# A change to a kernel

A Trainium2 kernel in raw Bass. Each change is traced through the code before it is run; then its result is given, and at the end why.

## The inputs

From the reference program:

~~~python
D_MODEL = 2048
BATCH = 1
SEQ = 256
DEPTH = 1
CHUNK = 64
D_MIX = D_MODEL
D_LRU = D_MIX // 2
D_POOL = D_MIX - D_LRU
LRU_HEADS = 16
LRU_HEAD_DIM = D_LRU // LRU_HEADS
CONV_WIDTH = 4
LRU_C = 8.0
POOL_WINDOWS = (2, 4, 8, 16)
POOL_GROUPS = len(POOL_WINDOWS)
POOL_GROUP_DIM = D_POOL // POOL_GROUPS
D_FF = ((8 * D_MODEL + 3 * 256 - 1) // (3 * 256)) * 256
N_MOD = 6
EPS = 1e-6
RET_HEADS = 4
RET_HEAD_DIM = 256
RET_WIDTH = RET_HEADS * RET_HEAD_DIM
RET_CHUNK = 128
RET_ROPE_THETA = 10000.0
MOBA_HEADS = 8
MOBA_HEAD_DIM = 128
MOBA_WIDTH = MOBA_HEADS * MOBA_HEAD_DIM
MOBA_BLOCK = 256
MOBA_TOPK = 3
MOBA_Q_CHUNK = 64
ROPE_THETA = 500000.0
ROT_DIM = MOBA_HEAD_DIM // 4
D_FF_2 = 5632
CONV_WIDTH_2 = 3
IN_SIZES = (RET_WIDTH, RET_WIDTH, RET_WIDTH, RET_WIDTH,
            MOBA_WIDTH, MOBA_WIDTH, MOBA_WIDTH,
            D_MODEL, D_MODEL)
IN_TOTAL = sum(IN_SIZES)
_drawn_inputs = setup_inputs
def setup_inputs(seed=0):
    out = dict(first_inputs(seed))
    for name, value in second_inputs(seed + 1).items():
        if name != "x":
            out[name + "_2"] = value
    return out
def setup_inputs(seed=0):
    import zlib
    import numpy as np
    out = dict(_drawn_inputs(seed))
    spreads = {}
    factors = {'g_norm_mix': 3.073,
     'b_conv': 3.804,
     'b_rg_a': 8.0,
     'b_rg_i': 8.0,
     'g_norm_ffn': 3.075,
     'ret_norm_w_2': 3.356,
     'conv_b_2': 8.0}
    for name, (base, spread) in spreads.items():
        noise = np.random.default_rng([zlib.crc32(name.encode()), seed]).standard_normal(out[name].shape)
        drawn = base * np.exp(spread * noise) if base else spread * noise
        out[name] = __import__('jax').numpy.asarray(drawn.astype(out[name].dtype))
    for name, factor in factors.items():
        out[name] = (out[name] * factor).astype(out[name].dtype)
    return out
~~~

## The kernel

This version passes the check below. Parts that the changes do not touch are left out, as marked.

~~~python
from contextlib import ExitStack
import concourse.bass as bass
import concourse.mybir as mybir
import numpy as np
F32 = mybir.dt.float32
F32R = mybir.dt.float32r
ACT = mybir.ActivationFunctionType
ALU = mybir.AluOpType
AX = mybir.AxisListType
P = 128
T = 256
D = 2048
DB = D // P
SLAB = 256
CHUNKS = 4
# ... lines 16 to 27 left out
N_MOD = 6
# ... lines 29 to 34 left out
IN_SLABS = (2 * D_LRU + D_LRU) // SLAB
OUT_SLABS = D // SLAB
IN2_SLABS = (4 * 1024 + 3 * 1024 + 2 * D) // SLAB
ADA_COLS = 1024
ADA_PARTS = N_MOD * D // ADA_COLS
ADA_FIRST = ADA_PARTS - 1
RIDE_PARTS = range(ADA_FIRST, ADA_PARTS)
ADA_ORDER = (2, 0, 3, 1, 4, 5, 8, 6, 9, 7, 10, 11)
PIECES = DB // 2
EARLY = 2
EARLY_RING = 4
LATE_SLOTS = (0, 1, 4, 5)
HALF_SLABS = 8
HALF_CHUNKS = 2 * HALF_SLABS
TENSOR_PARTS = 6
TENSOR_LAST = 6
TENSOR_PIECES = TENSOR_PARTS * PIECES + TENSOR_LAST
SUMS = [(n, k) for n in range(TENSOR_PARTS, ADA_PARTS) for k in range(2 * TENSOR_LAST if n == TENSOR_PARTS else 0, DB)]
# ... lines 53 to 59 left out
    at = [1, 1, 3, 3, 5, 5, 6, 6, 8, 8, 10, 10, 12, 12, 13, 13]
    at += [FOURS[r // 4] for r in range(TENSOR_PIECES - 4 * PIECES)]
    return at
RIDE_AT = _rides()
# ... lines 64 to 66 left out
LAST_RIDE = {n: RIDE_AT[min(PIECES * (n - EARLY + 1), len(RIDE_AT)) - 1] for n in range(EARLY, TENSOR_PARTS + 1)}
# ... lines 68 to 101 left out
def build(nc, dram, out):
    ctx = ExitStack()
    def at(name, shape, offset, dt=F32):
        return nc.alloc_sbuf_tensor_at(name, shape, dt, offset=offset)
    top = 16512
    def place(size):
        nonlocal top
        where, top = top, top + size
        return where
    raw = at("raw", [P, RAW, KT, SLAB], place(RAW * KT * SLAB * 4))
    split = at("split", [P, RING, KT, 2, SLAB], place(RING * KT * 2 * SLAB * 4), F32R)
    H_AT = place(DB * 2 * T * 4)
    h_s = at("h_s", [P, DB, 2, T], H_AT, F32R)
    MID = place(DB * 2 * T * 4)
    x_t = at("x_t", [P, DB, T], place(DB * T * 4))
    low = at("low", [P, 2, 2, T], place(2 * 2 * T * 4))
    val_at = place(2 * 2 * T * 4)
    val = at("val", [P, 2, 2, T], val_at)
    val4 = at("val4", [P, 4, T], val_at)
    par = at("par", [P, N_PARAMS], place(N_PARAMS * 4))
    mod = at("mod", [P, N_MOD * DB], place(N_MOD * DB * 4))
    ident = at("ident", [P, P], place(P * 4))
# ... lines 124 to 130 stand in the diff
    lam_p = at("lam_p", [P, LB], place(32))
    lam_8 = at("lam_8", [P, LB], place(32))
    lam_n8 = at("lam_n8", [P, LB], place(32))
    inv_n = at("inv_n", [P, 16], place(64))
    s_max = at("s_max", [P, 2], place(32))
    s_neg = at("s_neg", [P, 2], place(32))
    s_sum = at("s_sum", [P, 2], place(32))
    s_inv = at("s_inv", [P, 2], place(32))
    SSQ = place(2048)
    ssq = at("ssq", [P, 2, T], SSQ)
    RSTD = place(1024)
    rstd = at("rstd", [P, T], RSTD)
    diag = at("diag", [P, 2, P], RSTD)
    F = place(0)
# ... lines 145 to 153 left out
    g_r = at("g_r", [P, LB, T], MID + 24576)
    sig_m = at("sig_m", [P, DB, T], MID + 16384)
    WPAD = 16
# ... lines 157 to 163 stand in the diff
    part_f = at("part_f", [P, FFN_GROUPS[0], 2, 2, T], MID)
    down_0 = at("down_0", [P, DB, T], F + 24576)
    w_pool = at("w_pool_sb", [P, 4, 2, 256], MID + 8192)
    PAD = CONV - 1
    xr_pad = at("xr_pad", [P, LB, PAD + T], F + 28672)
    lru_t = at("lru_t", [P, LB, T], F + 28672)
    xc = at("xc", [P, LB, T], F + 36960)
    pool_a = at("pool_a", [P, 2, WPAD + T], F + 45152 + 2176)
    pool_b = at("pool_b", [P, 2, WPAD + T], SSQ)
    qk_m = at("qk_m", [P, MOBA_HEADS, 2, T], F)
    o_m = at("o_m", [P, MOBA_HEADS, 2, T], F, F32R)
    v_m = at("v_m", [P, 2, 1024], F + 16384)
    sig_r = at("sig_r", [P, DB, T], F + 16384)
    rope_r = at("rope_r", [P, 2, T], F + 32768)
    rope_m = at("rope_m", [ROT, 2, T], F + 34816)
    decay = at("decay", [P, RET_HEADS, T], F + 36864)
    cmask = at("cmask", [P, 3 * P], F + 40960)
    prob = at("prob", [P, 2, 3 * P], F + 42496)
    prob_t = at("prob_t", [P, 3 * P], F + 45568)
    turned_m = at("turned_m", [ROT, 2, T], F + 42496)
    PAD_2 = CONV_2 - 1
    sq_gf = at("sq_gf", [P, 2, 2, T], F + 16384)
    ssq_gf = at("ssq_gf", [P, 2, T], F + 20480)
    rstd_h = at("rstd_h", [P, T], F + 47360)
    rstd_col = at("rstd_col", [P, 2], F + 48384)
# ... lines 189 to 192 left out
    def col(name, k=0, n=1):
        a = PARAMS[name][0] + k
        return par[:, a:a + n]
    ps = ctx.enter_context(nc.psum_tensor("ps", [P, 2, 2, 512], F32))
    pm = [ctx.enter_context(nc.psum_tensor(f"pm{k}", [P, 512], F32)) for k in range(4)]
# ... lines 198 to 215 left out
    def ada_sums(n):
        return acc_ada[:, n % 2, :]
# ... lines 218 to 221 left out
    def sem(name):
        return ctx.enter_context(nc.semaphore(name))
# ... lines 224 to 238 left out
    rows_ready = sem("rows_ready")
    add_loaded = [sem(f"add_loaded{k}") for k in range(OUT_ADD_RING)]
    ada_added = sem("ada_added")
    diag_ready = sem("diag_ready")
    rstd_spread = sem("rstd_spread")
    half_done = sem("half_done")
# ... lines 245 to 251 stand in the diff
    x_updated = sem("x_updated")
    ssq_added = sem("ssq_added")
    gf_squared = sem("gf_squared")
# ... lines 255 to 313 left out
    S_IN = 0
    S_OUT = S_IN + IN_SLABS
# ... lines 316 to 334 left out
    block = ctx.enter_context(nc.Block())
    @block.sync
    def _(sp):
        sp.dma_start(par[:, :], dram["params"]).then_inc(params_loaded, 16)
        def load(pair, c, src, kt=KT):
            if not (isinstance(pair, int) and pair == 0):
                sp.wait_ge(lo_ready, 2 * CHUNKS * pair + c - RAW + 1)
            sp.dma_start(raw[:, c, 0:kt, :].rearrange("p k n -> p (k n)"), src).then_inc(raw_loaded[c], 16)
# ... lines 343 to 345 left out
        def load_ada(slot, n, i):
            part = ADA_ORDER[n]
            src = dram["w_ada"][2 * i * P:2 * i * P + 2 * P, part * ADA_COLS:(part + 1) * ADA_COLS]
            sp.dma_start(ada_slot(slot), src.rearrange("(k p) n -> p k n", p=P)).then_inc(ada_loaded[slot], 16)
        for piece in range(EARLY * PIECES):
            if piece >= EARLY_RING:
                sp.wait_ge(ada_multiplied, piece - EARLY_RING + 1)
# ... lines 353 to 355 left out
        for G in range(2, DOWN_0 + CHUNKS * OUT_SLABS):
            for r, at in enumerate(LOAD_AT):
                if at == G:
                    piece = EARLY * PIECES + r
                    slot, _, free = ada_place(piece)
                    if free > 0:
                        sp.wait_ge(ada_multiplied, free)
# ... lines 363 to 365 left out
            if G == X_AGAIN:
                sp.wait_ge(ada_multiplied, TENSOR_PIECES - 2)
                sp.dma_start(x_t[:, :, :], dram["x_fm"].rearrange("(b p) t -> p b t", p=P)).then_inc(x_loaded, 16)
            for j, at in enumerate(ADD_AT):
                if at == G - RAW:
                    where, slot, _ = add_slot(j)
                    if j == 0:
                        sp.wait_ge(chunk_used, CHUNKS * S_OUT)
                    elif j == OUT_ADDS:
                        sp.wait_ge(ada_multiplied, TENSOR_PIECES)
                    if OUT_ADD_RING <= j < OUT_ADDS:
                        sp.wait_ge(ada_added, j - OUT_ADD_RING + 1)
                    elif j >= OUT_ADDS + FFN_ADD_RING:
                        sp.wait_ge(ada_added, j - FFN_ADD_RING + 1)
                    part, k = ADA_ORDER[SUMS[j][0]], SUMS[j][1]
                    src = dram["w_ada"][k * P:(k + 1) * P, part * ADA_COLS:(part + 1) * ADA_COLS] if part < ADA_FIRST \
                        else dram["w_ada_late"][k * P:(k + 1) * P, part - ADA_FIRST]
                    sp.dma_start(where, src).then_inc(add_loaded[slot], 16)
# ... lines 384 to 388 left out
            if S < S_OUT:
                src = dram["w_in"][S, c]
            elif S < S_FFN:
                src = dram["w_out"][S - S_OUT, c]
            elif G < DOWN_0:
                half, r = divmod(G - PASS, PASS_CHUNKS)
                e, c = divmod(r, 2) if half or r >= CHUNKS else (r % 2, r // 2)
                src = (dram["w_ffn_gate"], dram["w_ffn_up"])[e % 2][e // 2, 2 * half + c]
            else:
                src = dram["w_ffn_down0"][(G - DOWN_0) // CHUNKS, (G - DOWN_0) % CHUNKS]
# ... lines 399 to 421 left out
        for j, (at, n) in enumerate(OUT_BLOCKS):
# ... lines 423 to 427 left out
    def _(pool):
        pool.memset(ones[:, :], 1.0).then_inc(constants, 1)
# ... lines 430 to 445 left out
        pool.wait_ge(evacuated, S_FFN + 2 * (2 * FFN_GROUPS[0] + OUT_SLABS) + HALF_SLABS + FFN_HALF)
# ... lines 447 to 459 left out
    def _(pe):
# ... lines 461 to 471 left out
        def multiply(G, slot, s, acts, k0, kt, first, last, tok=False, ready=None):
            pe.wait_ge(lo_ready, G + 1)
            for k in range(kt):
# ... lines 475 to 484 left out
                for b in range(2):
                    if tok:
                        mm = pe.matmul(ps[:, s, b, 0:SLAB], acts[:, k0 + k, 1, b * P:(b + 1) * P],
                                       split[:, slot, k, 0, :], start=False, stop=stop)
                    else:
                        mm = pe.matmul(ps[:, s, b, 0:T], split[:, slot, k, 1, b * P:(b + 1) * P],
                                       acts[:, k0 + k, 0, :], start=False, stop=stop)
            mm.then_inc(chunk_used, 1)
# ... lines 493 to 498 stand in the diff
            if i == 0 and n >= 2:
                pe.wait_ge(mod_ready, n - 1)
            pe.wait_ge(ada_loaded[slot], 16 * times)
# ... lines 502 to 536 stand in the diff
                pe.wait_ge(gf_added, OUT_SLABS)
                pe.matmul(pm[1][:, T:2 * T], ones[:, :], ssq_gf[:, 0, :], start=True, stop=False)
                pe.matmul(pm[1][:, T:2 * T], ones[:, :], ssq_gf[:, 1, :], start=False, stop=True)
            pe.matmul(pm[1][:, 0:T], ones[:, :], ssq[:, 0, :], start=True, stop=False)
            pe.matmul(pm[1][:, 0:T], ones[:, :], ssq[:, 1, :], start=False, stop=True).then_inc(ssq_summed, 1)
        def closing(S, s, acts, kt, n, turn):
            pe.wait_ge(evacuated, evac_count_of(S) - 1)
            for c in range(CHUNKS):
# ... lines 545 to 549 left out
                for k, b in order:
                    weights, x = split[:, c, k, :, b * P:(b + 1) * P], acts[:, c * kt + k, :, :]
                    first, last = c == 0 and k == 0, c == CHUNKS - 1 and k == kt - 1
                    pe.matmul(ps[:, s, b, 0:T], weights[:, 0, :], x[:, 0, :], start=first, stop=False)
                    pe.matmul(ps[:, s, b, 0:T], weights[:, 0, :], x[:, 1, :], start=False, stop=False)
                    mm = pe.matmul(ps[:, s, b, 0:T], weights[:, 1, :], x[:, 0, :], start=False, stop=last)
                    if last and b == 0:
                        mm.then_inc(half_done, 1)
                mm.then_inc(chunk_used, 1)
# ... lines 559 to 562 left out
            for k in range(2):
                for b, tokens in halves:
                    pe.matmul(pm[1][:, b:b + 1], ssq[:, k, tokens], ones[:, 0:1], start=(k == 0 and b == 0), stop=False)
            pe.wait_ge(half_squared, turn + 1)
            for b, tokens in halves:
                pe.matmul(pm[1][:, b:b + 1], val[:, s, 0, tokens], ones[:, 0:1], start=False, stop=False)
            pe.wait_ge(squared, OUT_SLABS * (n + 1))
            for b, tokens in halves:
                mm = pe.matmul(pm[1][:, b:b + 1], val[:, s, 1, tokens], ones[:, 0:1], start=False, stop=(b == 1))
            mm.then_inc(ssq_summed, 1)
            for b, tokens in halves:
                pe.wait_ge(diag_ready, 2 * turn + b + 1)
                pe.matmul(pm[1][:, T + b * P:T + (b + 1) * P], ones[:, :], diag[:, b, :], start=True, stop=True)\
                  .then_inc(rstd_spread, 1)
        def normed(k, n=None):
            def guard(c):
                if n is not None and c == 2:
                    sum_squares(n)
                pe.wait_ge(h_ready, DB * k + KT * (c + 1))
# ... lines 582 to 594 stand in the diff
                pe.wait_ge(side_loaded, 16 * 4)
            if q >= 1:
                pe.wait_ge(gates_read, q)
            for b in range(2):
                blk = 2 * q + b
                pe.matmul(pm[b][:, 0:T], rg_a[:, blk, :], xc[:, blk, :], start=True, stop=True)
                mm = pe.matmul(pm[b][:, T:2 * T], rg_i[:, blk, :], xc[:, blk, :], start=True, stop=True)
            mm.then_inc(gates_mm, 1)
        def pool_product(g):
# ... lines 604 to 609 left out
            for b in range(2):
                for k in range(2):
                    mm = pe.matmul(pm[0][:, b * T:(b + 1) * T], w_pool[:, g, k, b * P:(b + 1) * P],
                                   pool_x[:, g, k, WPAD:], start=(k == 0), stop=(k == 1))
            mm.then_inc(pool_mm, 1)
        def half_slab(E, after=None):
            if E >= 2:
                pe.wait_ge(evacuated, E - 1)
            for c in range(2):
                k0 = KT * (2 * (E // HALF_SLABS) + c)
# ... lines 620 to 640 left out
        def half_pairs():
            first_pair(S_FFN)
            for e in range(2, 2 * FFN_HALF):
                pe.wait_ge(evacuated, S_FFN + HALF_SLABS + e - 1)
# ... lines 645 to 694 left out
        def moba_turn(h):
# ... lines 696 to 699 left out
            for j in range(3):
                mm = pe.transpose(pm[2][:, j * P:(j + 1) * P], prob[:, h % 2, j * P:(j + 1) * P], ident[:, :])
            mm.then_inc(turned, 1)
# ... lines 703 to 710 left out
        def ret_score(h):
# ... lines 712 to 716 left out
            for k in range(2):
                mm = pe.matmul(pm[0][:, T:3 * P], qk_r[:, h, 1, k, P:T], qk_r[:, h, 0, k, P:T],
                               start=(k == 0), stop=(k == 1))
            mm.then_inc(ret_scores, 1)
        def ret_out(h):
# ... lines 722 to 725 left out
            for e in range(2):
                c0 = h * RET_DIM + e * P
                pe.matmul(pm[1][:, e * T:(e + 1) * T], v_r[:, 0, c0:c0 + P], prob[:, h % 2, 0:T], start=True, stop=False)
                mm = pe.matmul(pm[1][:, e * T + P:(e + 1) * T], v_r[:, 1, c0:c0 + P], prob[:, h % 2, T:3 * P],
                               start=False, stop=True)
            mm.then_inc(ret_mm, 1)
        def ret_sum(h):
# ... lines 733 to 736 left out
            pe.matmul(pm[2][:, 0:T], ones[:, :], val[:, 0, 1, :], start=False, stop=True).then_inc(ret_summed, 1)
        for q in range(IN2_SLABS):
# ... lines 739 to 742 left out
            if q == 2:
                pe.wait_ge(rstd_ready, 1)
                pe.wait_ge(ident_loaded, 16)
                for b in range(2):
                    mm = pe.matmul(pm[3][:, b:b + 1], rstd_h[:, b * P:(b + 1) * P], ident[:, 0:1], start=True, stop=True)
                mm.then_inc(rstd_turned, 1)
# ... lines 749 to 760 left out
        with pe.Fori(0, OUT_SLABS) as m:
            for s, acts in ((0, o_r), (1, o_m)):
                pe.wait_ge(evacuated, m * 2 + HALF_SLABS + FFN_HALF + S_MERGE + s - 1)
# ... lines 764 to 774 left out
    @block.scalar
    def _(act):
        def convert(pair, s, c, kt=KT):
# ... lines 778 to 781 left out
            act.activation(split[:, c, 0:kt, 0, :], raw[:, CHUNKS * s + c, 0:kt, :], ACT.Copy).then_inc(hi_ready, 1)
        def copy_low(E, s, used):
# ... lines 784 to 786 left out
            act.activation(low[:, s, :, :], ps[:, s, :, T:2 * T], ACT.Copy).then_inc(low_copied, 1)
        offset = [HALF_SLABS]
        def turn(pair, s, mid=None, kt_next=KT, closes=False):
            for c in range(CHUNKS):
                if s == 0:
                    convert(pair, 1, c, kt_next)
                elif not (closes and c == CHUNKS - 1):
                    convert(pair + 1, 0, c, kt_next)
                if mid is not None:
                    mid(c)
# ... lines 797 to 811 stand in the diff
                k_h, dst, gains = pre
                for b in range(2 * j, 2 * j + 2):
                    act.activation(dst[:, b, 0, :], x_t[:, b, :], ACT.Copy, scale=gains[:, b:b + 1]).then_inc(norm_hi, 1)
                if k_h == 2:
                    for b in range(2):
                        sq = act.activation(sq_gf[:, j % 2, b, :], x_t[:, 2 * j + b, :], ACT.Square,
                                            scale=col("g_norm_final", 2 * j + b))
# ... lines 819 to 832 left out
        def norm_block(k, shift, b):
            act.wait_ge(norm_t, DB * k + b + 1)
            act.activation(h_s[:, b, 0, :], scaled(k, b), ACT.Identity,
                           bias=mod[:, shift * DB + b:shift * DB + b + 1]).then_inc(norm_hi, 1)
        act.wait_ge(params_loaded, 16)
        act.activation(c_act[:, :], col("c", 0, DB), ACT.Silu).then_inc(c_ready, 1)
# ... lines 839 to 841 left out
                act.wait_ge(ssq_added, j - 1)
            act.activation(val[:, j % 2, :, :], x_t[:, 2 * j:2 * j + 2, :], ACT.Square).then_inc(squared, 1)
# ... lines 844 to 852 stand in the diff
            norm_block(0, 0, b)
            if b in (5, 7):
                convert(0, 0, (b + 1) // 2 - (b > 1))
        def half_turn(E, mid=None):
            for c in range(2):
# ... lines 858 to 866 stand in the diff
                        norm_block(0, 0, b)
                if mid is not None:
                    mid(c)
            copy_low(E, E % 2, 2 * E + 2)
        for E in range(HALF_SLABS):
            half_turn(E)
        def sigmoids(q):
            act.wait_ge(gates_mm, q + 1)
            for b in range(2):
                blk = 2 * q + b
                act.activation(gate_r[:, blk, :], pm[b][:, 0:T], ACT.Sigmoid, bias=col("b_rg_a", blk))
                last = act.activation(gate_i[:, blk, :], pm[b][:, T:2 * T], ACT.Sigmoid, bias=col("b_rg_i", blk))
            last.then_inc(gates_read, 1)
        def lru_decay(half):
# ... lines 881 to 886 left out
            for blk in range(4 * half, 4 * half + 4):
                last = act.activation(gate_r[:, blk, :], gate_r[:, blk, :], ACT.Exp, scale=lam_8[:, blk:blk + 1])
# ... lines 889 to 896 stand in the diff
                    lru_decay(q - 6)
                if c == 0 and q in (8, 9):
# ... lines 899 to 909 left out
        def gelu(j):
            act.wait_ge(evacuated, HALF_SLABS + 8 + j + 1)
            act.activation(val[:, j % 2, :, :], val[:, j % 2, :, :], ACT.Gelu_apprx_tanh).then_inc(gelu_ready, 1)
        def y_high(j):
            act.wait_ge(y_full, j + 1)
            act.activation(mid_s[:, LB + 2 * j:LB + 2 * j + 2, 0, :], xc[:, 2 * j:2 * j + 2, :], ACT.Copy).then_inc(y_hi, 1)
        def pool_high(g):
# ... lines 917 to 919 left out
            for b in range(2):
                ins = act.activation(mid_s[:, 2 * g + b, 0, :], pm[0][:, b * T:(b + 1) * T], ACT.Copy,
                                     scale=col("ls_pool", 2 * g + b))
            ins.then_inc(pool_hi, 1)
        for q in range(IN_SLABS):
            if q < HALF_SLABS:
                half_turn(HALF_SLABS + q, first_mid(q))
# ... lines 927 to 930 left out
        act.activation(s_inv[:, :], inv_n[:, 0:2], ACT.Sqrt)
        for q in range(OUT_SLABS):
# ... lines 933 to 939 stand in the diff
        for b in range(LB):
            norm_block(1, 3, b)
        def half_pairs():
            for i in range(2 * PASS_CHUNKS):
                G, e = PASS + i, i // 2
# ... lines 945 to 951 stand in the diff
                        norm_block(1, 3, b)
                E = S_FFN + HALF_SLABS + e
# ... lines 954 to 956 left out
                if i in (2, 3):
                    copy_low(S_FFN + HALF_SLABS + i - 2, i - 2, G + 1)
                elif i >= CHUNKS and i % 2 == 1:
                    copy_low(E, e % 2, G + 1)
        def ffn(first, n_sq, pre=None):
            for g, gu, n, down, kt, pairs in groups(first):
                def hidden_pair(i, kt_next=KT, mid=None):
                    pair = i + gu // 2
                    def up_mid(c):
# ... lines 966 to 968 left out
                        elif c == 0:
# ... lines 970 to 1017 left out
        def moba_copy(h):
# ... lines 1019 to 1021 left out
            act.activation(prob_t[:, :], pm[2][:, 0:3 * P], ACT.Copy).then_inc(prob_copied, 1)
        def moba_high(h):
            act.wait_ge(moba_mm, h + 1)
            act.activation(o_m[:, h, 0, :], pm[3][:, 0:T], ACT.Copy).then_inc(moba_hi, 1)
# ... lines 1026 to 1032 left out
        def ret_high(h):
            act.wait_ge(ret_full, h + 1)
            act.activation(o_r[:, 2 * h:2 * h + 2, 0, :], val[:, 0, :, :], ACT.Copy).then_inc(ret_hi, 1)
# ... lines 1036 to 1052 left out
        for q in range(IN2_SLABS):
# ... lines 1054 to 1058 left out
            if q >= 28:
                k = q - 28
                sg, j = (sig_r, k) if k < 8 else (sig_m, k - 8)
                act.wait_ge(evacuated, HALF_SLABS + FFN_HALF + S_IN2 + q + 1)
                act.activation(sg[:, 2 * j:2 * j + 2, :], val[:, q % 2, :, :], ACT.Sigmoid).then_inc(act_done, 1)
        for m in range(OUT_SLABS):
# ... lines 1065 to 1074 left out
            act.activation(h_s[:, 2 * m:2 * m + 2, 0, :], val[:, 0, :, :], ACT.Copy).then_inc(merged_hi, 1)
# ... lines 1076 to 1082 left out
    def _(dve):
        steps = Steps()
        def own(ins):
            ins.then_inc(dve_step, 1)
            dve.wait_ge(dve_step, steps.next())
# ... lines 1088 to 1093 left out
        def evacuate(E, s, dst, scale=None, plus=None):
            dve.wait_ge(low_copied, E + 1 - unsplit[0])
            both = low[:, s, :, :]
            if plus is not None:
                own(dve.tensor_tensor(both, ps[:, s, :, 0:T], both, ALU.add))
                ins = dve.tensor_tensor(dst, both, plus, ALU.add)
            elif scale is None:
                ins = dve.tensor_tensor(dst, ps[:, s, :, 0:T], both, ALU.add)
            else:
                own(dve.tensor_tensor(both, ps[:, s, :, 0:T], both, ALU.add))
                if scale == "columns":
# ... lines 1105 to 1110 left out
        offset = [HALF_SLABS]
        def turn(pair, s, dst, mid=None, kt_next=KT, scale=None, plus=None):
# ... lines 1113 to 1116 left out
                    convert(pair + 1, 0, c, kt_next)
                if mid is not None:
                    mid(c)
# ... lines 1120 to 1129 stand in the diff
                    (n, k), sums = SUMS[j], ada_sums(SUMS[j][0])
                    piece, slot, times = add_slot(j)
# ... lines 1132 to 1160 stand in the diff
            dve.wait_ge(squared, OUT_SLABS * n + j + 1)
            if j == 0:
                dve.tensor_copy(ssq[:, :, :], val[:, 0, :, :]).then_inc(ssq_added, 1)
            else:
                dve.wait_ge(ssq_added, SSQ_BEFORE[n] + j)
                dve.tensor_tensor(ssq[:, :, :], ssq[:, :, :], val[:, j % 2, :, :], ALU.add).then_inc(ssq_added, 1)
        def closing_residual(n, s, gate, turn):
            for b in range(2):
                if b == 0:
                    dve.wait_ge(half_done, turn + 1)
                else:
                    dve.wait_ge(chunk_used, CHUNKS * (S_OUT + OUT_SLABS if n == 1 else S_END))
                xs = x_t[:, DB - 2 + b, :]
                if gate is None:
                    ins = dve.tensor_tensor(xs, ps[:, s, b, 0:T], xs, ALU.add)
                else:
                    ins = dve.scalar_tensor_tensor(out=xs, in0=ps[:, s, b, 0:T],
                                                   scalar=mod[:, gate * DB + DB - 2 + b:gate * DB + DB - 1 + b],
                                                   in1=xs, op0=ALU.mult, op1=ALU.add)
# ... lines 1180 to 1184 left out
        def closing_rms(n, turn, between=lambda: None):
            dve.wait_ge(ssq_summed, n + 1)
            dve.tensor_scalar(s_sum[:, :], pm[1][:, 0:2], 1.0 / D, EPS, ALU.mult, ALU.add).then_inc(var_ready, 1)
# ... lines 1188 to 1212 left out
        def norm_low(k, shift, b):
            dve.wait_ge(norm_hi, DB * k + b + 1)
            dve.scalar_tensor_tensor(out=h_s[:, b, 1, :], in0=scaled(k, b),
                                     scalar=mod[:, shift * DB + b:shift * DB + b + 1],
                                     in1=h_s[:, b, 0, :].bitcast(F32), op0=ALU.add, op1=ALU.subtract).then_inc(h_ready, 1)
        def norm(k, shift, blocks, after=lambda b: None):
# ... lines 1219 to 1226 left out
        def residual(S, gate, k, dst_val):
            for b in range(2):
                xs = x_t[:, 2 * k + b, :]
                if gate is None:
                    ins = dve.tensor_tensor(xs, xs, dst_val[:, b, :], ALU.add)
                else:
                    ins = dve.scalar_tensor_tensor(out=xs, in0=dst_val[:, b, :],
# ... lines 1234 to 1242 stand in the diff
        dve.nop().then_inc(rows_ready, 1)
        dve.wait_ge(x_loaded, 16)
        for j in range(OUT_SLABS):
            add_squares(0, j)
        inv_rms(0)
        lam = col("lru_lambda", 0, LB)
# ... lines 1249 to 1251 left out
        own(dve.tensor_scalar(lam_z[:, :], lam_e[:, :], 2.0, None, ALU.add))
# ... lines 1253 to 1256 left out
        for n in (15, 13, 11, 9, 7, 5, 3):
            own(dve.scalar_tensor_tensor(out=lam_p[:, :], in0=lam_p[:, :], scalar=1.0 / n, in1=lam_q[:, :],
                                         op0=ALU.add, op1=ALU.mult))
        own(dve.scalar_tensor_tensor(out=lam_p[:, :], in0=lam_p[:, :], scalar=1.0, in1=lam_z[:, :],
                                     op0=ALU.add, op1=ALU.mult))
        own(dve.tensor_scalar(lam_e[:, :], lam, 0.0, None, ALU.min))
        own(dve.scalar_tensor_tensor(out=lam_z[:, :], in0=lam_p[:, :], scalar=-2.0, in1=lam_e[:, :],
                                     op0=ALU.mult, op1=ALU.add))
# ... lines 1265 to 1276 left out
        dve.wait_ge(mod_ready, 1)
# ... lines 1278 to 1282 left out
        dve.wait_ge(mod_ready, 2)
# ... lines 1284 to 1289 left out
        for E in range(HALF_SLABS):
            for c in range(2):
                half_converts(E, c)
                G = 2 * E + c
                if G == LAST_RIDE[2] + 3:
                    dve.wait_ge(mod_ready, 3)
# ... lines 1296 to 1299 left out
                if G == LAST_RIDE[3] + 1:
                    finish_ada(3)
                    dve.wait_ge(mod_ready, 4)
# ... lines 1303 to 1307 left out
        def conv(q):
            for j in range(CONV):
                tap = CONV - 1 - j
                for b in range(2):
                    blk = 2 * q + b
                    src = xr_pad[:, blk, tap:tap + T]
# ... lines 1314 to 1322 left out
        def multiplier(half):
# ... lines 1324 to 1327 left out
            dve.scalar_tensor_tensor(out=lru_t[:, r, :].rearrange("p b t -> p (b t)"), in0=buf.rearrange("p b t -> p (b t)"),
                                     scalar=1.0, in1=lru_t[:, r, :].rearrange("p b t -> p (b t)"),
                                     op0=ALU.add, op1=ALU.mult).then_inc(mult_sq, 1)
# ... lines 1331 to 1349 left out
        def windows(g):
# ... lines 1351 to 1353 left out
            src, n = x, 1
            for j in range(g + 1):
                dst = bufs[j % 2]
                own(dve.tensor_tensor(dst[:, :, WPAD:], src[:, :, WPAD:], src[:, :, WPAD - n:WPAD - n + T], ALU.add))
                src, n = dst, 2 * n
# ... lines 1359 to 1417 left out
        def add_gf_squares(j):
# ... lines 1419 to 1421 left out
            else:
                dve.wait_ge(gf_added, j)
                dve.tensor_tensor(ssq_gf[:, :, :], ssq_gf[:, :, :], sq_gf[:, j % 2, :, :], ALU.add).then_inc(gf_added, 1)
        def residual_turn(S, k, gate, n_norm, pair, s, kt_next=KT, mid=None, last=False, pre=None):
            two = pre is not None and pre[0] == 2
            end = n_norm == 4
            late = two and k == OUT_SLABS - 1
# ... lines 1429 to 1452 left out
            if k == OUT_SLABS - 1:
                if pre is not None:
                    pre_low(pre, k)
                if late:
# ... lines 1457 to 1460 left out
        def out_mid(q):
            def mid(c):
                if c == 0 and q == 0:
                    y_low(3)
                finish_rides(CHUNKS * (S_OUT + q) + c)
            return mid
        dve.wait_ge(mod_ready, 6)
        dve.wait_ge(x_loaded, 32)
# ... lines 1469 to 1475 stand in the diff
        convert(S_FFN // 2, 0, CHUNKS - 1)
        def conv_2(s, i):
            base = s * FB
            for j in range(CONV_2):
                tap = CONV_2 - 1 - j
                for b in range(2):
                    src = up_pad[:, s, b, tap:tap + T]
# ... lines 1483 to 1485 left out
                    if j == 0:
                        bias = par[:, bass.ds(k + PARAMS["conv_b_2"][0], 1)]
                        ins = dve.tensor_scalar(dst, src, w, bias, ALU.mult, ALU.add)
                    else:
                        ins = dve.scalar_tensor_tensor(out=dst, in0=src, scalar=w, in1=dst, op0=ALU.mult, op1=ALU.add)
# ... lines 1491 to 1493 left out
        def half_pairs(hidden):
            for i in range(2 * PASS_CHUNKS):
                G, e = PASS + i, i // 2
                ahead = G + RING
                convert(ahead // (2 * CHUNKS), ahead // CHUNKS % 2, ahead % CHUNKS)
# ... lines 1499 to 1511 stand in the diff
                        norm_low(1, 3, b)
                if G == LAST_ADD[9] + 5:
                    dve.wait_ge(h_ready, 2 * DB)
                    own(dve.tensor_tensor(gain[:, :], col("g_norm_final", 0, DB), col("attn_norm_w_2", 0, DB), ALU.mult))
                E = S_FFN + HALF_SLABS + e
                if i in (2, 3):
                    evacuate(S_FFN + HALF_SLABS + i - 2, i - 2, part_f[:, 0, i - 2, :, :])
                elif i >= CHUNKS and i % 2 == 1:
# ... lines 1520 to 1526 left out
        def ffn(first, n_sq, gate, mid_s=mid_s, pre=None):
            scale = rstd if first == S_FFN2 else None
            for g, gu, n, down, kt, pairs in groups(first):
# ... lines 1530 to 1555 left out
                if first == S_FFN and g == 0:
                    half_pairs(hidden)
                    offset[0] = HALF_SLABS + FFN_HALF
# ... lines 1559 to 1572 left out
                    steps.enter(i - done, per)
                    hidden_pair(i)
                steps.leave(n - 1 - done)
# ... lines 1576 to 1582 stand in the diff
                            steps.enter(i, 2)
                        for s in range(2):
                            turn(i + down // 2, s, val[:, s, :, :], plus=down_0[:, bass.ds(i * 4 + 2 * s, 2), :] if two else None)
                            for b in range(2):
                                k = i * 4 + (2 * s + b)
                                xs = x_t[:, bass.ds(k, 1), :].rearrange("p b t -> p (b t)")
                                if gate is None:
                                    dve.tensor_tensor(xs, xs, val[:, s, b, :], ALU.add)
                                else:
                                    dve.scalar_tensor_tensor(out=xs, in0=val[:, s, b, :],
                                                             scalar=mod[:, bass.ds(k + gate * DB, 1)],
                                                             in1=xs, op0=ALU.mult, op1=ALU.add)
# ... lines 1595 to 1602 left out
        def final_x(k):
            for b in range(2 * k, 2 * k + 2):
                dve.scalar_tensor_tensor(out=x_t[:, b, :], in0=x_t[:, b, :], scalar=col("g_norm_final", b),
                                         in1=rstd[:, :], op0=ALU.mult, op1=ALU.mult)
        def rotate_m(j):
# ... lines 1608 to 1616 left out
            dve.tensor_tensor(xs, xs, t, ALU.add).then_inc(rotated, 1)
# ... lines 1618 to 1650 left out
        def ret_variance(h):
            dve.wait_ge(ret_summed, h + 1)
            dve.tensor_scalar(rstd[:, :], pm[2][:, 0:T], 1.0 / RET_DIM, EPS, ALU.mult, ALU.add).then_inc(ret_var, 1)
# ... lines 1654 to 1724 left out
        for m in range(OUT_SLABS):
# ... lines 1726 to 1740 left out
            dve.tensor_tensor(val[:, 0, :, :], val[:, 0, :, :], val[:, 1, :, :], ALU.add).then_inc(merged_t, 1)
# ... lines 1742 to 1751 left out
        for at, n in OUT_BLOCKS:
# ... lines 1753 to 1804 left out
        at = 0
# ... lines 1806 to 1809 left out
def kernel(**inputs):
# ... lines 1811 to 1814 left out
    dram = {k[3:]: nc.dram_tensor(k, v.shape, F32, kind="ExternalInput").ap() for k, v in arrays.items()}
# ... lines 1816 to 1819 left out
~~~

## The check

Each version is built for the chip and then run in the instruction-level simulator with its race detector on. The run must end, and the outputs must be finite and agree with the reference within bounds. A version can fail by a data race, a semaphore race, a deadlock, NaN or inf, wrong values, a read of memory that it has not written, or a refusal by the build. The simulator fills memory that was never written with NaN and refuses most reads of bytes that still belong to an earlier tile. The race detector takes semaphore waits and drains, with what follows from them, as order. Queue order serves between TensorE's matmuls and transposes, except in the row-tile case below; on another engine it does not order a compute instruction's write after an earlier compute instruction's read, whatever the distance. It also counts as data races, when nothing orders them, two engines on one PSUM bank and 32-partition quadrant, reads included; two matmuls from different row tiles of one tiling mode into one bank and quadrant; and two Pool instructions in which different Q7 cores both read or both write the same 16 partitions, the cores being counted from each operand's start partition. A wait on an engine's compute instruction covers its earlier compute instructions. Most reads of SBUF or PSUM bytes last written under another tensor's name are refused, padding included.

## Change 1, to the kernel above

~~~diff
--- before.py
+++ after.py
@@ -124,7 +124,6 @@
     ones = at("ones", [P, P], place(P * 4))
     gain = at("gain", [P, DB], place(DB * 4))
     c_act = at("c_act", [P, DB], place(DB * 4))
-    sel = at("sel", [P, 2], place(32))
     lam_e = at("lam_e", [P, LB], place(32))
     lam_z = at("lam_z", [P, LB], place(32))
     lam_q = at("lam_q", [P, LB], place(32))
@@ -157,7 +156,7 @@
     ride = at("ride", [P, 2, 2, ADA_COLS], F)
     ride_2 = at("ride_2", [P, 2, 2, ADA_COLS], MID + 16384)
     pool_x = at("pool_x", [P, 4, 2, WPAD + T], F + 16384)
-    row = at("row", [P, 512], F + 25088)
+    turned_ada = at("turned_ada", [P, SLAB], F + 25088)
     add_out = at("add_out", [P, OUT_ADD_RING, ADA_COLS], H_AT)
     add_ffn = at("add_ffn", [P, FFN_ADD_RING, ADA_COLS], F)
     acc_ada = at("acc_ada", [P, 2, ADA_COLS], F + 16384)
@@ -245,7 +244,7 @@
     x_half = sem("x_half")
     half_squared = sem("half_squared")
     ada_multiplied = sem("ada_multiplied")
-    row_copied = sem("row_copied")
+    ada_summed = sem("ada_summed")
     ada_turned = sem("ada_turned")
     mod_ready = sem("mod_ready")
     squared = sem("squared")
@@ -493,6 +492,15 @@
         offset = [HALF_SLABS]
         def evac_count_of(S):
             return S + offset[0]
+        def by_quadrant(wide, late=False):
+            if late:
+                return wide.rearrange("k (g q j) -> k g j q", g=4, j=8)
+            return wide.rearrange("k (j g q) -> k g j q", j=8, g=4)
+        def quadrants(n, weights, wide, start, stop):
+            for g in range(4):
+                mm = pe.matmul(pm[2 + n % 2][32 * g:32 * g + 1, 0:SLAB].rearrange("p (j q) -> p j q", j=8),
+                               weights, wide[:, g, :, :], start=start, stop=stop)
+            return mm
         def multiply_ada(piece):
             n, i = piece // PIECES, piece % PIECES
             slot, times, _ = ada_place(piece)
@@ -502,35 +510,20 @@
             src = ada_slot(slot)
             for e in range(2):
                 k = 2 * i + e
-                for h in range(2):
-                    g = 32 * (2 * h + e)
-                    mm = pe.matmul(pm[2 + n % 2][g:g + 1, :], c_act[:, k:k + 1], src[:, e, 512 * h:512 * h + 512],
-                                   start=(i == 0), stop=(piece == TENSOR_PIECES - 1 or i == PIECES - 1))
+                mm = quadrants(n, c_act[:, k:k + 1], by_quadrant(src[:, e, :]), k == 0, n < TENSOR_PARTS and k == DB - 1)
             mm.then_inc(ada_multiplied, 1)
-        def turn_ada(n):
-            pe.wait_ge(row_copied, n + 1)
-            for j in range(4):
-                mm = pe.matmul(pm[2 + n % 2][:, 2 * j:2 * j + 2], row[:, j * P:(j + 1) * P], sel[:, :],
-                               start=True, stop=True)
-            mm.then_inc(ada_turned, 1)
-        def turn_sums(n):
+        def multiply_sums(n):
             pe.wait_ge(ada_added, sums_done(n))
-            pe.wait_ge(mod_ready, n)
-            sums = ada_sums(n + (n == ADA_PARTS - 1))
-            for j in range(8):
-                block = sums[:, j * P:(j + 1) * P]
-                mm = pe.matmul(pm[3 - n % 2][:, j:j + 1], block, ones[:, 0:1], start=True, stop=True)
-            mm.then_inc(ada_turned, 1)
+            pe.wait_ge(mod_ready, n - 1)
+            mm = quadrants(n, ones[:, 0:1], by_quadrant(ada_sums(n), late=n == ADA_PARTS - 1), n > TENSOR_PARTS, True)
+            mm.then_inc(ada_summed, 1)
         def ride_along(G):
             for r, at in enumerate(RIDE_AT):
                 if at == G:
                     multiply_ada(EARLY * PIECES + r)
-            for n, at in LAST_RIDE.items():
-                if at + (1 if n == 3 else 2 if n == 2 else 3) == G:
-                    turn_ada(n)
             for n, at in LAST_ADD.items():
                 if at + (3 if G < PASS else 2) == G:
-                    turn_sums(n)
+                    multiply_sums(n)
         def sum_squares(n):
             pe.wait_ge(ssq_added, SSQ_BEFORE[n] + OUT_SLABS)
             if n == 2:
@@ -582,13 +575,11 @@
             return guard
         pe.wait_ge(constants, 1)
         pe.wait_ge(c_ready, 1)
-        pe.wait_ge(rows_ready, 7)
+        pe.wait_ge(rows_ready, 3)
         for piece in range(EARLY * PIECES):
             multiply_ada(piece)
             if piece == 4:
                 sum_squares(0)
-            if piece % PIECES == PIECES - 1:
-                turn_ada(piece // PIECES)
         def gates(q):
             pe.wait_ge(conv_ready, q + 1)
             if q == 0:
@@ -797,15 +788,6 @@
             S = 2 * pair + s
             if not closes:
                 copy_low(S + offset[0], s, CHUNKS * S + CHUNKS)
-        def copy_row(n):
-            act.wait_ge(ada_multiplied, min(PIECES * (n + 1), TENSOR_PIECES))
-            if n >= 1:
-                act.wait_ge(ada_turned, n)
-            act.activation(row[:, :], pm[2 + n % 2][:, :], ACT.Copy).then_inc(row_copied, 1)
-        def copy_rides(G):
-            for n, at in LAST_RIDE.items():
-                if at + 1 == G and n != 3:
-                    copy_row(n)
         def square(n, j, pre=None):
             act.wait_ge(x_updated, OUT_SLABS * (n - 1) + j + 1)
             if pre is not None:
@@ -844,9 +826,7 @@
         root(0)
         act.wait_ge(lam_abs, 1)
         act.activation(lam_e[:, :], lam_p[:, :], ACT.Exp, scale=-1.0).then_inc(lam_exp, 1)
-        copy_row(0)
         convert(0, 0, 0)
-        copy_row(1)
         convert(0, 0, 1)
         act.wait_ge(mod_ready, 2)
         for b in range(LB):
@@ -858,9 +838,6 @@
                 G = 2 * E + c
                 ahead = G + RING
                 convert(ahead // (2 * CHUNKS), ahead // CHUNKS % 2, ahead % CHUNKS)
-                copy_rides(G)
-                if G == LAST_RIDE[3]:
-                    copy_row(3)
                 if G == LAST_RIDE[3] + 1:
                     act.wait_ge(mod_ready, 4)
                     for b in range(LB, DB):
@@ -889,8 +866,6 @@
             last.then_inc(decays, 1)
         def first_mid(q):
             def mid(c):
-                if q >= HALF_SLABS:
-                    copy_rides(CHUNKS * (S_IN + q) + c)
                 if c == 1 and 2 <= q <= 5:
                     sigmoids(q - 2)
                 if c == 1 and q in (6, 7):
@@ -933,7 +908,6 @@
             def mid(c):
                 if c == 0 and q >= 1:
                     square(1, q - 1)
-                copy_rides(CHUNKS * (S_OUT + q) + c)
             turn((S_OUT + q) // 2, q % 2, mid, closes=q == OUT_SLABS - 1)
         closing_squares(1, 1, 0)
         convert(S_FFN // 2, 0, CHUNKS - 1)
@@ -945,7 +919,7 @@
                 ahead = G + RING
                 convert(ahead // (2 * CHUNKS), ahead // CHUNKS % 2, ahead % CHUNKS)
                 if G == LAST_ADD[9] + 4:
-                    act.wait_ge(mod_ready, 11)
+                    act.wait_ge(mod_ready, 10)
                 if G in (LAST_ADD[9] + 4, LAST_ADD[9] + 5):
                     half = (G - LAST_ADD[9] - 4) * LB // 2
                     for b in range(LB + half, LB + half + LB // 2):
@@ -1120,10 +1094,14 @@
             evacuate(2 * pair + s + offset[0], s, dst, scale, plus)
         def finish_ada(n):
             part = ADA_ORDER[n]
+            if n < TENSOR_PARTS:
+                dve.wait_ge(ada_multiplied, PIECES * (n + 1))
+            else:
+                dve.wait_ge(ada_summed, n - TENSOR_PARTS + 1)
+            dve.transpose(turned_ada[:, :], pm[2 + n % 2][:, 0:SLAB]).then_inc(ada_turned, 1)
             dve.wait_ge(ada_turned, n + 1)
-            dve.tensor_tensor(mod[:, part * 8:part * 8 + 8].rearrange("p (h j) -> p h j", h=2),
-                              pm[2 + n % 2][:, 0:8].rearrange("p (j h) -> p h j", h=2),
-                              col("b_ada", part * 8, 8).rearrange("p (h j) -> p h j", h=2), ALU.add).then_inc(mod_ready, 1)
+            dve.tensor_tensor(mod[:, part * 8:part * 8 + 8], turned_ada[:, :].rearrange("p (j q) -> p j q", j=8)[:, :, 0],
+                              col("b_ada", part * 8, 8), ALU.add).then_inc(mod_ready, 1)
         def add_rides(G):
             for j, at in enumerate(ADD_AT):
                 if at == G:
@@ -1132,29 +1110,16 @@
                     dve.wait_ge(add_loaded[slot], 16 * times)
                     if j == 0 or SUMS[j - 1][0] < n:
                         dve.tensor_scalar(sums, piece, c_act[:, k:k + 1], None, ALU.mult).then_inc(ada_added, 1)
-                    elif j == len(SUMS) - 1:
-                        dve.wait_ge(ada_added, j)
-                        pj = dict(p=P, j=8)
-                        dve.scalar_tensor_tensor(out=ada_sums(n + 1).rearrange("q (j p) -> q p j", **pj),
-                                                 in0=piece.rearrange("q (p j) -> q p j", **pj), scalar=c_act[:, k:k + 1],
-                                                 in1=sums.rearrange("q (p j) -> q p j", **pj),
-                                                 op0=ALU.mult, op1=ALU.add).then_inc(ada_added, 1)
                     else:
                         dve.wait_ge(ada_added, j)
                         dve.scalar_tensor_tensor(out=sums, in0=piece, scalar=c_act[:, k:k + 1], in1=sums,
                                                  op0=ALU.mult, op1=ALU.add).then_inc(ada_added, 1)
             for n, at in LAST_ADD.items():
                 if at + (4 if G < PASS else 3) == G:
-                    part = ADA_ORDER[n]
-                    dve.wait_ge(ada_turned, n + 2)
-                    here = mod[:, part * 8:part * 8 + 8]
-                    if n == TENSOR_PARTS:
-                        dve.wait_ge(mod_ready, n + 1)
-                    dve.tensor_tensor(here, pm[3 - n % 2][:, 0:8], here if n == TENSOR_PARTS else col("b_ada", part * 8, 8),
-                                      ALU.add).then_inc(mod_ready, 1)
+                    finish_ada(n)
         def finish_rides(G):
             for n, at in LAST_RIDE.items():
-                if at + (3 if n == 2 else 4) == G and n != 3:
+                if at + (3 if n == 2 else 4) == G and n != 3 and n < TENSOR_PARTS:
                     finish_ada(n)
             add_rides(G)
         def add_squares(n, j):
@@ -1234,9 +1199,6 @@
                                                    scalar=mod[:, gate * DB + 2 * k + b:gate * DB + 2 * k + b + 1],
                                                    in1=xs, op0=ALU.mult, op1=ALU.add)
             return ins
-        own(dve.memset(sel[:, :], 0.0))
-        for g in range(4):
-            dve.memset(sel[32 * g:32 * g + 1, g // 2:g // 2 + 1], 1.0).then_inc(rows_ready, 1)
         for k in range(2, 4):
             dve.memset(pm[k][:, :], 0.0).then_inc(rows_ready, 1)
         dve.wait_ge(c_ready, 1)
@@ -1469,7 +1431,7 @@
         for q in range(OUT_SLABS):
             residual_turn(S_OUT + q, q, 2, 1, (S_OUT + q) // 2, q % 2, mid=out_mid(q))
         dve.wait_ge(ident_loaded, 16)
-        dve.wait_ge(mod_ready, 9)
+        dve.wait_ge(mod_ready, 8)
         modulated_gain(4, "g_norm_ffn", 0, LB)
         closing_rms(1, 0)
         norm(1, 3, range(LB))
@@ -1499,13 +1461,13 @@
                 finish_rides(G)
                 late = G - LAST_ADD[8] - 4
                 if late == 0:
-                    dve.wait_ge(mod_ready, 10)
+                    dve.wait_ge(mod_ready, 9)
                     modulated_gain(4, "g_norm_ffn", LB, LB)
                 if 0 <= late < 4:
                     for b in range(LB + 2 * late, LB + 2 * late + 2):
                         norm_scaled(1, b).then_inc(norm_t, 1)
                 if G == LAST_ADD[9] + 4:
-                    dve.wait_ge(mod_ready, 11)
+                    dve.wait_ge(mod_ready, 10)
                 if G in (LAST_ADD[9] + 4, LAST_ADD[9] + 5):
                     half = (G - LAST_ADD[9] - 4) * LB // 2
                     for b in range(LB + half, LB + half + LB // 2):
@@ -1576,7 +1538,7 @@
                 hidden_pair(n - 1, kt)
                 two = g == 1 and gate is not None
                 if two:
-                    dve.wait_ge(mod_ready, ADA_PARTS + 1)
+                    dve.wait_ge(mod_ready, ADA_PARTS)
                 if g < len(FFN_GROUPS) - 1:
                     with dve.Fori(0, OUT_SLABS // 2) as i:
                         if two:
~~~

### Trace

1. The hunks, in order.
- `sel` goes, freeing 32 bytes. `row` [P,512] at F+25088 becomes `turned_ada` [P,256] at F+25088. `row_copied` becomes `ada_summed`.
- PE: `multiply_ada` now writes `pm[2 + n % 2]` rows 0/32/64/96, columns 0:256, through `by_quadrant`. `turn_ada` and `turn_sums` go, `multiply_sums` comes. The wait `rows_ready` 7 becomes 3.
- ACT: `copy_row`, `copy_rides` and all their calls go.
- DVE: `finish_ada` transposes PSUM into `turned_ada` and adds the bias. The special last add goes. Sums finish through `finish_ada`, and the `sel` memsets go.
- `mod_ready` waits fall by one: 9 to 8, 10 to 9, 11 to 10, ADA_PARTS+1 to ADA_PARTS.

2. Are the values in the right place? For the normal layout, quadrant g receives column 128j+32g+q at PSUM position 32j+q of row 32g. The Trainium skill's VectorE page says that the DVE transpose works on independent 32×32 blocks. Thus `turned_ada[32g+q, 32j]` is PSUM `[32g, 32j+q]`, which is weight column 128j+p with p=32g+q. The read `[:, :, 0]` gives eight columns j, matching `mod[:, part*8+j]`. For the late layout, `(g q j)` takes column 8(32g+q)+j = 8p+j, the same order that the removed `q (p j)` rearrangement gave. Values close.

3. Are the operands legal? `c_act[:, k:k+1]` and `ones[:, 0:1]` have K=128, M=1, with output starts 0, 32, 64, 96 and N=256 fp32, half a bank. The moving pattern keeps partitions in dim 0. The transpose has one PSUM input and a 4-byte SBUF output. It reads all 128 rows; the rows other than 32g hold zeros from `dve.memset(pm[k][:, :], 0.0)`.

4. Accumulation. For n=0, start is set at k=0 on each of the four quadrants and stop at k=15. The PSUM page gives a clear per bank × quadrant, so the four rows do not disturb each other. For n=6, k=0..11 run with no stop, then `multiply_sums(6)` has start = (6 > 6) = False and stop = True, joining the last four k. In the printed code n=7 uses pm[3], and gates and pool use pm[0] and pm[1], so the open pm[2] group is left alone. For n=7..11 start is True. Closed.

5. Counts. `rows_ready`: two pm memsets plus the nop are 3. `mod_ready`: formerly n=6 incremented twice, so n=7 done was 9 and is now 8; n=8 gives 9, n=9 gives 10, n=11 gives 12 = ADA_PARTS. `ada_summed` for n=6 is 1 and for n=11 is 6. `ada_turned` rises once per `finish_ada`. `finish_ada(5)` waits for 48 pieces, of 54 in all. `n < TENSOR_PARTS` stops n=6 from finishing at its last ride. Closed.

6. PSUM reuse. The first piece of n=2 waits `mod_ready` 1, so n=0 has left pm[2]. `multiply_sums(7)` waits 6, so n=5 has left pm[3]; `multiply_sums(8)` waits 7, so n=6 has left pm[2]; n=11 waits 10, so n=9 has left pm[3]. The `mod_ready` increment follows the self-wait on `ada_turned`, so the transposing read is complete. No bank conflict between DVE and PE.

7. Does the next transpose overwrite `turned_ada` before the earlier add has read it? DVE queue order does not serve. For n=2 and n=3, `dve.wait_ge(mod_ready, 3)` and `4` stand in the loop. For sums, n+1's later adds wait on `ada_added`, which covers the instructions before it. For n=0 to n=1 the waits on 1 and 2 are printed but the `finish_ada` calls between them are left out. Nothing printed shows a fault.

8. The accumulators. `ada_sums(n)` alternates two slots. `finish_ada(n)` waits `ada_summed`, so PE has read the slot before n+2 writes it; for the last part there is no longer a second slot in use. Closed.

9. Bytes of `turned_ada`. It spans F+25088 to F+26112. `pool_x` is 4·2·272·4 = 8704 bytes from F+16384 and ends at F+25088: no overlap. `acc_ada` ends at F+24576. `xr_pad` starts at F+28672. `down_0` starts at F+24576 and holds 16·256·4 = 16384 bytes, so it covers `turned_ada` entirely: down_0 bytes 512..1535, which are block 0 tokens 128..255 and block 1 tokens 0..127.

10. Is the lifetime of these bytes longer than before? `row` was written only by `copy_row`, for n=0..6, long before the first FFN. `turned_ada` is written by `finish_ada` for every n up to 11. The old finish for sums read PSUM straight into `mod` and touched no byte here. So a new write for n=10 and n=11 lands inside the range of `down_0`.

11. When do n=10 and n=11 finish relative to `down_0`? The adds use `add_ffn` at F..., then `acc_ada` to F+24576, and `down_0` begins exactly there, a layout which allows adds and `down_0` to live together. Group 0's down product is kept ungated in `down_0`, and only at `two = g == 1` does the code `wait_ge(mod_ready, ADA_PARTS)` and use `plus=down_0` followed by the gate multiply. That is the shape needed when the gate, `ADA_ORDER` parts 10 and 11, is not ready during group 0's down pass. The sync loop that loads adds also runs `range(2, DOWN_0 + CHUNKS * OUT_SLABS)`, through the whole down pass.

12. The consequence if n=11 finishes in that pass: the first down slab fills blocks 0 and 1, then the transpose writes `turned_ada` over part of them. Group 1's first trip, i=0, s=0, reads `down_0[:, ds(0, 2), :]`, including bytes last written under the name `turned_ada`. That read is refused. `ADD_AT`, `LAST_ADD` and the unrolled group-0 down lines are left out, so the exact G is not printed; if n=11 finished before DOWN_0 the overlap would be harmless.

13. Weighing. Mapping, flags, counts and bank hand-overs close. The riskiest new access is the transpose into `turned_ada` for n=10 and 11, inside `down_0`, and no printed line closes it. The deferred gate and the abutting layout make overlap in time more likely than not. The forecast is a refused read of `down_0` in group 1's down pass, with moderate confidence.

Verdict before the run: it reads memory that it has not written, or goes out of bounds (chance of passing: 42 in 100).

### Result

The version read memory that it had not written, or went out of bounds.

~~~text
RuntimeError: Attempt to read data for sbuf tensor down_0_95 (id: 52) accessed memory that's potentially conflicting with
  - turned_ada_90 (line 105, 
~~~

## Trying a fix

Steps 9 to 12 found this fault. The message, cut inside its list, names `down_0_95` as the tensor read and `turned_ada_90` as a conflicting one: the `turned_ada` write at F+25088 inside `down_0`, which starts at F+24576. The late transposes need 1024 bytes outside `down_0`.

~~~diff
--- before.py
+++ after.py
@@ -1099,7 +1099,8 @@
             else:
                 dve.wait_ge(ada_summed, n - TENSOR_PARTS + 1)
-            dve.transpose(turned_ada[:, :], pm[2 + n % 2][:, 0:SLAB]).then_inc(ada_turned, 1)
+            where = turned_ada[:, :] if n < TENSOR_PARTS else acc_ada[:, n % 2, 0:SLAB]
+            dve.transpose(where, pm[2 + n % 2][:, 0:SLAB]).then_inc(ada_turned, 1)
             dve.wait_ge(ada_turned, n + 1)
-            dve.tensor_tensor(mod[:, part * 8:part * 8 + 8], turned_ada[:, :].rearrange("p (j q) -> p j q", j=8)[:, :, 0],
+            dve.tensor_tensor(mod[:, part * 8:part * 8 + 8], where.rearrange("p (j q) -> p j q", j=8)[:, :, 0],
                               col("b_ada", part * 8, 8), ALU.add).then_inc(mod_ready, 1)
         def add_rides(G):
~~~

From n=6 on, the transpose writes the part's own `acc_ada` slot, which PE has finished reading once `ada_summed` counts; the slot ends at F+24576, where `down_0` starts. The new risk is the first add of part n+2 overwriting the slot before the bias add has read it; the `ada_added` waits of part n+1's later adds likely order that. The early parts keep `turned_ada`. A left-out user of these bytes, or a hidden race, remains possible. Chance of passing: 77 in 100.

The patched version passed the check.

The run confirms that no refused read remains; it was not run on a chip. The patch cures the fault: late parts no longer touch the bytes of `down_0`. It adds no wait and gives up no part of the change, but holds each slot until the bias add has read it. The forecast's "the slot ends at F+24576" is true of odd parts; slot 0 ends at F+20480. Its ordering by later `ada_added` waits rests on left-out schedule lines.

## Why change 1 failed

The deciding rule is the check's: most reads of SBUF or PSUM bytes last written under another tensor's name are refused, and the read of `down_0` here was. Before the change, the finish for sums added PSUM straight into `mod`, so no late part wrote scratch bytes there. If the transpose lands over stored sums, as the refused read indicates, those bytes hold the transposed block, modulation sums without their bias among zeros, and a chip would use them in place of group 0's products, times the gate, in x: harm, not run.

The trace in hindsight. The forecast was right, and by the true cause. Steps 9 to 12 decided it, and they hold: the overlap in bytes, the wider use of `finish_ada`, and the read through `plus=down_0`.

Steps 11 and 12 rested on left-out `ADD_AT` and `LAST_ADD`, inferring the overlap in time from the late `dve.wait_ge(mod_ready, ADA_PARTS)` and the abutting layout; the message settles that a conflicting write did precede a read. Which parts were late stays unprinted, since the patched version moves all from n=6 on.

Step 7 left open the reuse of `turned_ada` between n=0 and n=1. The patched version keeps that code for n below 6, so the check raises no objection there; the `finish_ada` calls around the printed waits remain unprinted.

To carry over. When a scratch buffer gains new uses later in a kernel with fixed SBUF offsets, compare its bytes with every tensor alive at each new write, the latest included, not only with the neighbours of the first.
